# A change to a kernel

A Trainium2 kernel in raw Bass. Each change is traced through the code before it is run; then its result is given, and at the end why.

## The inputs

From the reference program:

~~~python
D_MODEL = 1024
BATCH = 1
SEQ = 256
DEPTH = 2
CTX_LEN = 256
GRID_W = 64
HEAD_DIM = 64
ROPE_THETA = 10000.0
QBLK = 128
EPS = 1e-6
A_HEADS = (D_MODEL // 2) // HEAD_DIM
A_KV_HEADS = A_HEADS // 4
A_WIDTH = A_HEADS * HEAD_DIM
B_WIDTH = D_MODEL - A_WIDTH
CONV_WIDTH = 31
AB_IN = A_WIDTH + 2 * A_KV_HEADS * HEAD_DIM + 2 * B_WIDTH
C_HEADS = (D_MODEL // 2) // HEAD_DIM
C_KV_HEADS = C_HEADS // 4
C_WIDTH = C_HEADS * HEAD_DIM
WINDOW = 128
D_WIDTH = D_MODEL - C_WIDTH
POOL_SIZES = (2, 4, 8, 16)
POOL_GROUP_WIDTH = D_WIDTH // len(POOL_SIZES)
CD_IN = C_WIDTH + 2 * C_KV_HEADS * HEAD_DIM + D_WIDTH
N_EXPERT_GROUPS = 4
EXPERTS_PER_GROUP = 8
N_EXPERTS = N_EXPERT_GROUPS * EXPERTS_PER_GROUP
TOP_K_INNER = 2
D_EXPERT = D_MODEL // 2
MOE_BLOCK = 128
NSA_HEADS = 8
NSA_KV_GROUPS = 1
NSA_HPG = NSA_HEADS // NSA_KV_GROUPS
SB_HEADS = 4
SB_HEAD_DIM = 128
ROPE_THETA_2 = 500000.0
ROT_DIM = HEAD_DIM // 4
CMP_BLOCK = 32
CMP_STRIDE = 16
CMP_HIDDEN = 256
SEL_BLOCK = 64
def setup_inputs(seed=0):
    out = dict(first_inputs(seed))
    for name, value in second_inputs(seed + 1).items():
        if name != "x":
            out[name + "_2"] = value
    return out
def setup_inputs(seed=0):
    import zlib
    import numpy as np
    out = dict(_drawn_inputs(seed))
    spreads = {}
    factors = {'ln1_g': 5.877,
     'q_norm_a': 8.0,
     'k_norm_a': 8.0,
     'conv_b': 13.86,
     'conv_ln_g': 18.039,
     'conv_ln_b': 18.31,
     'q_norm_c': 28.703,
     'k_norm_c': 26.235,
     'sink_c': 8.0,
     'pool_scale': 20.15,
     'rt_grp_b': 33.964,
     'rt_exp_b': 25.531,
     'ln2_g': 4.93,
     'norm_g_2': 2.929,
     'cmp_pe_2': 4.852}
    for name, (base, spread) in spreads.items():
        noise = np.random.default_rng([zlib.crc32(name.encode()), seed]).standard_normal(out[name].shape)
        drawn = base * np.exp(spread * noise) if base else spread * noise
        out[name] = jnp.asarray(drawn.astype(out[name].dtype))
    for name, factor in factors.items():
        out[name] = (out[name] * factor).astype(out[name].dtype)
    return out
~~~

## The kernel

This version passes the check below. Parts that the changes do not touch are left out, as marked.

~~~python
from contextlib import ExitStack
import concourse.bass as bass
from concourse import mybir
F32 = mybir.dt.float32
I32 = mybir.dt.int32
U32 = mybir.dt.uint32
ALU = mybir.AluOpType
ACT = mybir.ActivationFunctionType
AX_X = mybir.AxisListType.X
P = 128
D = 1024
KC = D // P
NX = 256
TG = 2
QT = NX // P
# ... lines 16 to 27 left out
NG, NE, DE = 4, 32, 512
EC = DE // P
RL = NG + NE
SLOTS = 64
# ... lines 32 to 40 left out
COL_SB = 512 + 6 * 64 + 24
COL_MG = COL_SB + 3 * 512
TWO_PI = 6.283185307179586
# ... lines 44 to 50 stand in the diff
          ("sink", HEADS), ("pool_scale", BC), ("rt_w", 2 * KC * RL), ("rt_b", 2 * RL)]
CONSTS = [("ident", P), ("headones", P), ("rot_a", P), ("swap", P), ("rot_b", P), ("dup0", P), ("dup1", P),
          ("tri_strict", P), ("negtri", P), ("trineg", P), ("band1", P), ("m01", P), ("iota", P),
          ("cos", NX), ("sin", NX), ("maskc", QT * NCMP), ("visc", QT * NCMP), ("invf", 1), ("eps", 1), ("fold", 2)]
LPARAMS = [("norm_g", 4 * KC), ("pe", 2 * (CB // 2)), ("w2", 2 * 2 * 64)]
# ... lines 56 to 61 left out
RING = 6
SLAB = 4096
def hybrid_program(nc, xT_in, params_in, consts_in, invcnt_in, lparams_in, pos_in, mod_w, w_in_ab, w_out_ab, w_in_cd,
                   w_out_cd, pool_w, ex_gate, ex_up, ex_down, w_in_2, cmp_w1, w_nsa_o, w_sb_o, w_out_2, w_ff1, w_ff2,
                   outT, y_rows):
    po, n_par = offsets(PARAMS)
    co, n_con = offsets(CONSTS)
    lo, n_lp = offsets(LPARAMS)
    ctx = ExitStack()
    with ctx:
        def sb(name, shape, dt=F32):
            return ctx.enter_context(nc.sbuf_tensor(name, shape, dt))
        def sem(name):
            return ctx.enter_context(nc.semaphore(name))
        ring = sb("ring", [P, RING, SLAB])
        xT = sb("xT", [P, TG, KC, NX])
        hT = sb("hT", [P, TG, KC, NX])
        cat = sb("cat", [P, 8, 512])
        sqb = sb("sqb", [P, 4, 512])
        E = sb("E", [P, 9216])
        par = sb("par", [P, n_par])
        con = sb("con", [P, n_con])
        lpar = sb("lpar", [P, n_lp])
        ones = sb("ones", [P, P])
        negones = sb("negones", [P, P])
        mneg = sb("mneg", [P, P])
        stdv = sb("stdv", [P, 512])
        modv = sb("modv", [P, 2, 48, 2])
        scale1 = sb("scale1", [P, 2, KC, 2])
        scale2 = sb("scale2", [P, 2, KC, 2])
        condv = sb("condv", [P, KC, 32])
        mrow = E[:, 6144:6656]
# ... lines 94 to 97 left out
        ps = ctx.enter_context(nc.psum_tensor("ps", [P, 8, 512], F32))
        def pc(name, a=0, n=None):
            at, w = po[name]
            return par[:, at + a:at + (w if n is None else a + n)]
        def cc(name):
            at, w = co[name]
            return con[:, at:at + w]
# ... lines 105 to 110 stand in the diff
        qk = e3(0, QKC, 512)
        kswap = E[:, 2560:3072]
        vtok = e3(3072, 4, P)
        GP = NX + 2 * HALO
        gpad = E[:, 3584:3584 + BC * TG * GP].rearrange("p (c g t) -> p c g t", c=BC, g=TG)
# ... lines 116 to 122 left out
        NTM = 4
# ... lines 124 to 133 left out
        lg = E[:, 8192:8336].rearrange("p (n r) -> p n r", n=NTM)
# ... lines 135 to 139 left out
        cum = e3(8496, 4, NE)
        M1 = e3(8624, 3, NTM * NE)
        gi8 = sb("gi8", [P, NTM, 8], U32)
        ei8 = sb("ei8", [P, NTM, 8], U32)
        slotf = sb("slotf", [P, NTM, 2])
        sloti = sb("sloti", [P, NTM * 2], I32)
# ... lines 146 to 162 left out
        trig = sb("trig", [P, 2, NX])
        cos2, sin2 = trig[:, 0, :], trig[:, 1, :]
# ... lines 165 to 179 left out
        cond_ready = sem("cond_ready")
        mod_mm = sem("mod_mm")
        mod_ev = sem("mod_ev")
        mod_fold = sem("mod_fold")
        mod_ready = sem("mod_ready")
        sq_ready = sem("sq_ready")
        ssq_mm = sem("ssq_mm")
        std_ready = sem("std_ready")
        rstd_ready = sem("rstd_ready")
        xn_ready = sem("xn_ready")
        h_ready = sem("h_ready")
# ... lines 191 to 222 left out
        out_mm = sem("out_mm")
        x_ready = sem("x_ready")
        dchain = sem("dve_chain")
# ... lines 226 to 235 left out
        for l in range(2):
# ... lines 237 to 239 left out
            moe[l]["w_in"] = [sem(f"w_in{r}_{l}") for r in range(RING)]
        stored_all = sem("stored_all")
        yg_in = [[sem(f"yg_in{l}{n}") for n in range(NTM if l == 0 else QT)] for l in range(2)]
# ... lines 243 to 245 left out
        mix_ready = sem("mix_ready")
        yt_mm = sem("yt_mm")
# ... lines 248 to 254 stand in the diff
        r2_ready = sem("r2_ready")
        cmp_mm = sem("cmp_mm")
# ... lines 257 to 271 left out
        wo_mm = sem("wo_mm")
# ... lines 273 to 276 left out
        xo_ready = sem("xo_ready")
# ... lines 278 to 282 left out
        spnop = sem("spnop")
# ... lines 284 to 288 left out
        MOD0 = 4
# ... lines 290 to 298 left out
        AB_IN, AB_OUT = MOD0, len(stream_a) - 2
        def mod_at(j):
            return j if j < MOD0 else j + 4
        NA, NB_ = len(stream_a), len(stream_b)
# ... lines 303 to 314 left out
        P2N, WON = 34, 16
# ... lines 316 to 339 left out
        def _(sp):
            sp.dma_start(con[:, :], consts_in).then_inc(inputs_in, 16)
            sp.dma_start(par[:, :], params_in).then_inc(inputs_in, 16)
            sp.dma_start(xT[:, :, :, :], xT_in).then_inc(inputs_in, 16)
            sp.dma_start(E[:, 0:NX].bitcast(I32), pos_in).then_inc(inputs_in, 16)
            def static_loads(stream, n0):
                for j, (src, shape, _used) in enumerate(stream):
                    n = n0 + j
                    if j >= RING:
                        s, v = stream[j - RING][2]
                        sp.wait_ge(s, v)
                    sp.dma_start(slab(n, shape), src).then_inc(slab_in[n % RING], 16)
                    if stream is stream_b and j == NB_ - 1:
                        sp.wait_ge(h_ready, 3 * KC)
                        sp.dma_start(invcnt, invcnt_in).then_inc(invcnt_ready, 16)
            def expert_stream(l, before):
                sems = moe[l]
                sp.wait_ge(plan_ready, l + 1)
                pairs = sp.value_load(blki[0:1, MAXB:MAXB + 1], min_val=1, max_val=MAXB // 2)
                for s, v in before:
                    sp.wait_ge(s, v)
                with sp.Fori(0, pairs) as i:
# ... lines 362 to 365 left out
                    for w in range(3):
                        if w < 2:
                            sp.wait_ge(sems["gu_mm"], 2 * i + w + 1)
                        else:
                            sp.wait_ge(sems["y_mm"], i + 1)
                        sp.sem_inc(spnop, 1)
                        for u in range(2):
                            src, shape = loads[u][w]
                            sp.dma_start(slab(2 * w + u, shape), src).then_inc(sems["w_in"][2 * w + u], 16)
                sp.wait_ge(sems["gu_mm"], 2 * pairs + 2)
                sp.sem_inc(spnop, 1)
                sp.wait_ge(sems["y_mm"], pairs + 1)
# ... lines 378 to 385 stand in the diff
                    if j < RING:
                        last = USED2 - 1 - (USED2 - 1 - j) % RING
                        sp.wait_ge(wo_mm, i * WON + KC + last - J_F2 + 1)
                    else:
                        s, per, v = slabs[j - RING][2]
# ... lines 391 to 402 stand in the diff
            return row.rearrange("p (g t) -> p g t", g=TG)
        def src_of(full, k):
            return xT[:, :, k, :] if full else xT[:, 0, k, :]
        def hsrc(full, k):
            return hT[:, :, k, :] if full else hT[:, 0, k, :]
# ... lines 408 to 414 left out
        def _(act):
            chain = [0]
            def link(ins):
                chain[0] += 1
# ... lines 419 to 441 stand in the diff
                act.activation(dst, src, func, **kw).then_inc(proj_ev, 1)
            def qsq(g, c, w):
# ... lines 444 to 446 left out
                act.activation(sqb[:, g % 2, 0:w], qk[:, c, 0:w], ACT.Square).then_inc(qsq_ready, 1)
            def qstd(g, w):
# ... lines 449 to 451 left out
                act.activation(sqb[:, 2 + g % 2, 0:w], ps[:, 5, 0:w], ACT.Sqrt, bias=eps, scale=1.0 / DH).then_inc(qstd_ready, 1)
# ... lines 453 to 458 left out
            def attend_pt(n, u, nblk):
                act.wait_ge(tr_mm, n + 1)
                act.activation(probT[:, u, 0:nblk, :], ps[:, 2 + u, 0:nblk * P].rearrange("p (b q) -> p b q", b=nblk),
                               ACT.Copy).then_inc(pt_ready, 1)
            proj_n = {"qk": {}}
# ... lines 464 to 479 stand in the diff
                    evac(base + c, qk[:, c, 0:wc], ps[:, c % 4, 0:wc])
                    proj_n["qk"][g0 + c] = base + c + 1
# ... lines 482 to 498 left out
                act.wait_ge(swap_mm, layer + 1)
                act.activation(kswap, ps[:, 6, :], ACT.Copy).then_inc(swap_ev, 1)
                units = attention_units(layer)
                for s in range(len(units) + 1):
                    if s < len(units):
# ... lines 504 to 509 left out
                        else:
                            attend_exp(n, u, [((0, 512), 0)], SC_A)
                            if layer == 1:
                                act.activation(es[:, u, :], pc("sink", h, 1), ACT.Exp, bias=nb[:, u, 0:1]).then_inc(sink_ready, 1)
                    if full and 1 <= s <= 24 - MOD0:
                        act.wait_ge(mod_mm, MOD0 + s)
                        act.activation(mrow, ps[:, 6, :], ACT.Copy).then_inc(mod_ev, 1)
# ... lines 517 to 524 left out
                if full:
                    act.wait_ge(cd_ready, 1)
                    for c in range(BC):
                        act.activation(sqb[:, c, :], cat[:, 4 + c, :], ACT.Square).then_inc(csq_ready, 1)
                    act.wait_ge(cvar_mm, 1)
                    act.activation(stdv[:, :], ps[:, 5, :], ACT.Sqrt, bias=eps, scale=1.0 / 512).then_inc(cstd_ready, 1)
                    for c in range(BC):
# ... lines 532 to 539 stand in the diff
                if h % 2 == 1 and last:
                    act.wait_ge(pv_mm, n + 1)
                    w = 512 if layer == 0 else NX
                    act.activation(cat[:, h // 2, 0:w], ps[:, 4 + (h // 2) % 2, 0:w], ACT.Copy).then_inc(o_ready, 1)
            def experts(l):
                nt = NTM if l == 0 else QT
                sems = moe[l]
                for q in range(2 * nt):
                    act.wait_ge(ht_mm, (0, 2 * NTM)[l] + q + 1)
                    act.activation(htok[:, q // 2, (q % 2) * 512:(q % 2) * 512 + 512], ps[:, 4 + q % 3, :], ACT.Copy).then_inc(ht_ev, 1)
# ... lines 550 to 555 left out
                act.sem_inc(sems["y_ready"], 1)
                act.sem_inc(sems["y_stored"], 16)
                def gathered(count):
                    act.wait_ge(sems["xg_mm"], count)
                    act.activation(xg, ps[:, 0:2, :].rearrange("p b (k s) -> p (b k) s", s=PAIR), ACT.Copy).then_inc(sems["xg_ready"], 1)
                gathered(1)
                with act.Fori(0, pairs) as i:
# ... lines 563 to 567 left out
                    act.activation(yb, ps[:, 6:8, :].rearrange("p a b -> p (a b)"), ACT.Copy).then_inc(sems["y_ready"], 1)
                    act.wait_ge(sems["y_ready"], i + 2)
                    act.dma_start(y_rows[bass.ds(i * PAIR, PAIR), :], yb).then_inc(sems["y_stored"], 16)
                act.wait_ge(sems["y_stored"], 16 * pairs + 16)
                act.sem_inc(stored_all, 1)
            block1(0)
            experts(0)
            block1(1)
# ... lines 576 to 585 stand in the diff
                for n in range(4):
                    ev2(n, qp[:, n, :], ps[:, n % 4, 0:NX]).then_inc(p2_ev, 1)
                for n in range(4, 7):
                    ev2(n, kv[:, n - 4, :], ps[:, n % 4, 0:NX]).then_inc(p2_ev, 1)
                ev2(7, vsw, ps[:, 3, 0:NX].rearrange("p (n d) -> p n d", n=QT))
                ev2(7, gates[:, :, :], ps[:, 3, NX:NX + 48].rearrange("p (n d) -> p n d", n=QT), ACT.Sigmoid).then_inc(p2_ev, 1)
                for n in range(8, 12):
                    ev2(n, sbq[:, n - 8, :], ps[:, n % 4, 0:NX], scale=SC_B).then_inc(p2_ev, 1)
# ... lines 594 to 600 left out
                act.activation(hcmp[:, :, :], ps[:, 6, 0:64].rearrange("p (v c) -> p v c", v=4), ACT.Copy).then_inc(cmp_ready, 1)
# ... lines 602 to 606 left out
                act.activation(scmp, scmp, ACT.Exp, scale=SC_A).then_inc(pce_ready, 1)
                act.wait_ge(pct_mm, i + 1)
                act.activation(pcT, ps[:, 4, :].rearrange("p (b q) -> p b q", b=4), ACT.Copy).then_inc(pct_ready, 1)
# ... lines 610 to 613 left out
                act.activation(spl, spl, ACT.Exp, scale=-1.0).then_inc(sb_act, 1)
                act.wait_ge(sb_act, 5 * i + 2)
                act.activation(spl, spl, ACT.Ln, bias=1.0).then_inc(sb_act, 1)
# ... lines 617 to 619 left out
                act.activation(osb, ps[:, 0:SBH, 0:NX], ACT.Copy).then_inc(sb_act, 1)
                for s in range(2 * HEADS + 2):
# ... lines 622 to 629 left out
                    if s >= 2 and (s - 2) % 4 == 3:
                        n, c = 40 + 16 * i + s - 2, (s - 2) // 4
                        act.wait_ge(pv_mm, n + 1)
                        act.activation(onsa[:, c, :], ps[:, 4 + c % 2, 0:NX], ACT.Copy).then_inc(o_ready, 1)
                def out_norm(c):
                    for m in range(KC):
                        act.wait_ge(wo_mm, WON + WON * i + KC * c + m + 1)
                        if m >= 4:
                            act.wait_ge(nss_mm, WON * i + KC * c + m - 3)
                        act.activation(yres[:, m, :], ps[:, m % 4, 0:NX], ACT.Copy)
                        act.activation(sqb[:, m % 4, 0:NX], ps[:, m % 4, 0:NX], ACT.Square).then_inc(nsq_ready, 1)
# ... lines 641 to 648 stand in the diff
                        act.wait_ge(ffh_ready, 32 * i + m - 3)
                    act.activation(sqb[:, m % 4, 0:NX], ps[:, m % 4, 0:NX], ACT.Relu).then_inc(f1_ev, 1)
# ... lines 651 to 654 left out
        def _(pe):
            def take_slab(n, shape):
                pe.wait_ge(slab_in[n % RING], 16 * (n // RING + 1))
                return slab(n, shape)
            def mm_chunk(out, w, m0, rhs, nk=KC, start=True, stop=True):
# ... lines 660 to 670 stand in the diff
                    pe.wait_ge(mod_ev, j)
                for k in range(KC):
                    q = k % 4
                    ins = pe.matmul(ps[32 * q:32 * q + 32, 6, :], condv[:, k, :], w[:, k, :], start=k < 4, stop=k >= 4)
                ins.then_inc(mod_mm, 1)
            def mod_columns(j):
                pe.wait_ge(mod_ev, j + 1)
                bank, at = (5, 8 * j) if j < MOD0 else (7, 8 * (j - MOD0))
                for m in range(4):
                    ins = pe.matmul(ps[:, bank, at + 2 * m:at + 2 * m + 2], mrow[:, m * P:m * P + P], cc("fold"), start=True, stop=True)
                ins.then_inc(mod_fold, 1)
            def qss(g, c, w):
# ... lines 683 to 685 left out
                pe.matmul(ps[:, 5, 0:w], cc("headones"), sqb[:, g % 2, 0:w], start=True, stop=True).then_inc(qss_mm, 1)
# ... lines 687 to 691 left out
            def block1(layer):
                full = layer == 0
# ... lines 694 to 699 stand in the diff
                        pe.wait_ge(proj_ev, base + n - 3)
                w = take_slab(n0, (KC, 512))
                wq = 512 if full else NX
                for c in range(QC):
                    mm_chunk(ps[:, c, 0:wq], w, c * P, lambda k: hsrc(full, k)).then_inc(proj_mm, 1)
                w = take_slab(n0 + 1, (KC, 512))
                bank_free(4)
                mm_chunk(ps[:, 0, :], w, 0, lambda k: hsrc(True, k)).then_inc(proj_mm, 1)
# ... lines 708 to 713 left out
                for n in range(8):
# ... lines 715 to 717 left out
                    if full or n < BC:
                        bank_free(6 + n)
                        mm_chunk(ps[:, (6 + n) % 4, 0:wq], w, (m % 4) * P, lambda k: hsrc(full, k)).then_inc(proj_mm, 1)
                    if n < QKC:
                        qss(g0 + n, n, 512 if n == QC else wq)
                    if 1 <= n <= QKC:
                        qrot(g0 + n - 1, n - 1)
                pe.wait_ge(rope_ready, g0 + QKC)
# ... lines 726 to 731 stand in the diff
                        n, h, kind = units[s]
                        if s >= 2:
# ... lines 734 to 755 left out
                    if s >= 2:
# ... lines 757 to 760 left out
                        if ch >= 2 and h % 2 == 0 and kind == 0:
                            pe.wait_ge(o_ready, 4 * layer + ch - 1)
# ... lines 763 to 773 left out
                if full:
                    mod_columns(23)
                    pe.wait_ge(conv_ready, 1)
                    for c in range(BC):
# ... lines 778 to 787 stand in the diff
                    pe.wait_ge(pool_ready, BC)
                    for g in range(BC):
                        ins = pe.matmul(ps[:, 6 + g // 2, (g % 2) * NX:(g % 2) * NX + NX], wp[:, g, :], pt_pool[:, g, :], start=True, stop=True)
# ... lines 791 to 804 stand in the diff
                    pe.wait_ge(pt_ready, n - 1)
                for b, (c0, c1) in enumerate(blocks):
                    ins = pe.transpose(ps[:, 2 + u, b * P:b * P + P], prob[:, u, c0:c1], ident)
                ins.then_inc(tr_mm, 1)
            def experts(l):
                nt = NTM if l == 0 else QT
                sems = moe[l]
                pe.wait_ge(h_ready, KC * (2 * l + 2))
# ... lines 813 to 820 left out
                for q in range(2 * nt):
                    if q >= 3:
                        pe.wait_ge(ht_ev, (0, 2 * NTM)[l] + q - 2)
# ... lines 824 to 835 left out
                pe.wait_ge(ht_ev, (2 * NTM, 2 * NTM + 2 * QT)[l])
                pairs = pe.value_load(blki[0:1, MAXB:MAXB + 1], min_val=1, max_val=MAXB // 2)
                pe.sem_inc(sems["gu_mm"], 2)
                pe.sem_inc(sems["y_mm"], 1)
# ... lines 840 to 873 left out
                for n in range(nt):
                    t = (0, NTM)[l] + n
                    pe.wait_ge(mix_ready, t + 1)
                    if n >= 2:
                        pe.wait_ge(x2_ready, t - 1)
# ... lines 879 to 890 stand in the diff
            experts(1)
            def layer2(i):
                call = 4 + 2 * i
                def take(j, shape):
                    pe.wait_ge(slab_in[j % RING], slab2_count(i, j))
# ... lines 896 to 898 left out
                pe.wait_ge(h_ready, KC * call + KC)
# ... lines 900 to 903 left out
                def chunks(n, j, count, width=512):
                    w = take(j, (KC, width))
                    for c in range(count):
                        bank_free(n + c)
                        mm_chunk(ps[:, (n + c) % 4, 0:NX], w, c * P, hn).then_inc(p2_mm, 1)
# ... lines 909 to 1017 left out
                for m in range(KC):
# ... lines 1019 to 1021 left out
                    mm_chunk(ps[:, m % 4, NX:512], ws, m * P, lambda k: osb[:, k, :], 4).then_inc(y2_mm, 1)
                def out_norm(c, chunk):
                    for m in range(KC + 1):
                        if m < KC:
                            if m >= 4:
                                pe.wait_ge(nsq_ready, WON * i + KC * c + m - 3)
                            chunk(m).then_inc(wo_mm, 1)
                        if m >= 1:
                            pe.wait_ge(nsq_ready, WON * i + KC * c + m)
                            pe.matmul(ps[:, 7, 0:NX], ones[:, :], sqb[:, (m - 1) % 4, 0:NX], start=m == 1, stop=m == KC).then_inc(nss_mm, 1)
# ... lines 1032 to 1035 left out
                pe.wait_ge(h_ready, KC * call + 2 * KC)
                for j in range(8):
                    w = take(J_F1 + j, (KC, 512))
                    for c in range(4):
                        m = 4 * j + c
                        if m >= 4:
                            pe.wait_ge(f1_ev, 32 * i + m - 3)
                        mm_chunk(ps[:, m % 4, 0:NX], w, c * P, hn).then_inc(f1_mm, 1)
                pe.wait_ge(ffh_ready, 32 * i + 32)
# ... lines 1045 to 1051 stand in the diff
        def _(dve):
            chain = [0]
            def link(ins):
                chain[0] += 1
                ins.then_inc(dchain, 1)
                dve.wait_ge(dchain, chain[0])
            def step(ins, back):
                chain[0] += 1
                ins.then_inc(dchain, 1)
# ... lines 1061 to 1073 stand in the diff
            dve.memset(negones[:, :], -1.0)
            dve.memset(pcp[:, :, :, :], 0.0)
# ... lines 1076 to 1082 stand in the diff
            link(dve.tensor_scalar(kf, kf, MAGIC, None, ALU.add))
            link(dve.tensor_scalar(kf, kf, MAGIC, None, ALU.subtract))
            for part in (C1, C2, C3):
                link(dve.scalar_tensor_tensor(ang, kf, -part, ang, ALU.mult, ALU.add))
            link(dve.tensor_scalar(cos2, ang, TWO_PI / 4, None, ALU.add))
            link(dve.tensor_scalar(kf, cos2, TWO_PI / 2, -TWO_PI, ALU.is_gt, ALU.mult))
            link(dve.tensor_tensor(cos2, cos2, kf, ALU.add))
            link(dve.tensor_scalar(cos2, cos2, 3.1415925, -3.1415925, ALU.min, ALU.max))
            dve.tensor_scalar(sin2, ang, 3.1415925, -3.1415925, ALU.min, ALU.max).then_inc(trig_ready, 1)
            def mod_bias(l, m0, m1, bank, at):
                n = m1 - m0
                bias = pc("mod_b", 48 * l + m0, n).unsqueeze(2).broadcast_to([P, n, 2])
                return dve.tensor_tensor(modv[:, l, m0:m1, :], ps[:, bank, at:at + 2 * n].rearrange("p (m c) -> p m c", c=2), bias, ALU.add)
            def mod_scale(dst, l, at, gain):
# ... lines 1097 to 1105 stand in the diff
            def modulation_rest():
                dve.wait_ge(mod_fold, 24)
                mod_bias(0, 4 * MOD0, 48, 7, 0)
                link(mod_bias(1, 0, 48, 7, 2 * (48 - 4 * MOD0)))
                mod_scale(scale2, 0, 32, "ln2_g")
                mod_scale(scale1, 1, 8, "ln1_g")
                mod_scale(scale2, 1, 32, "ln2_g").then_inc(mod_ready, 1)
            def qk_norm(g, c, w, gain):
# ... lines 1114 to 1116 left out
                dve.scalar_tensor_tensor(qk[:, c, 0:w], qk[:, c, 0:w], gain, r[:, 0:w], ALU.mult, ALU.mult).then_inc(qn_ready, 1)
# ... lines 1118 to 1121 left out
                dve.tensor_tensor(qk[:, c, 0:NX], qk[:, c, 0:NX], r[:, 0:NX], ALU.add).then_inc(rope_ready, 1)
# ... lines 1123 to 1133 left out
            def unit_max(n, u, views, sc):
                dve.wait_ge(sc_mm, n + 1)
                w = views.shape[1]
                return dve.tensor_reduce(mx[:, u, 0:w], views, AX_X, ALU.max), w
            def block1(layer):
                full = layer == 0
# ... lines 1140 to 1145 stand in the diff
                    qk_norm(g0 + c, c, 512 if c == QC else w, pc(("qn_a", "qn_c")[layer] if c < QC else ("kn_a", "kn_c")[layer]))
                taps = iter(())
# ... lines 1148 to 1184 left out
                if full:
# ... lines 1186 to 1189 left out
                    dve.sem_inc(conv_ready, 1)
# ... lines 1191 to 1196 left out
                    for c in range(BC):
                        dve.tensor_tensor(cat[:, 4 + c, :], cat[:, 4 + c, :], stdv[:, :], ALU.mult).then_inc(cn_ready, 1)
# ... lines 1199 to 1203 left out
                for m in range(KC):
                    dve.wait_ge(out_mm, KC * layer + m + 1)
# ... lines 1206 to 1208 left out
                    ins.then_inc(x_ready, 1)
                norm(2 * layer + 1, full)
            def pool_windows(base):
                dve.wait_ge(invcnt_ready, 16)
                for c in range(BC):
# ... lines 1214 to 1225 left out
                    dve.tensor_tensor(pt_pool[:, c, :], pt_pool[:, c, :], upad[:, c, PPAD:PPAD + NX], ALU.subtract).then_inc(pool_ready, 1)
            def experts(l):
# ... lines 1228 to 1247 left out
                dve.tensor_tensor(rsc[:, 2, 0:nt], em8[:, 0:nt, 1], em8[:, 0:nt, 0], ALU.subtract).then_inc(gmax_ready, 1)
# ... lines 1249 to 1251 left out
                dve.tensor_tensor(M1[:, 2, 0:nt * NE], M1[:, 0, 0:nt * NE], M1[:, 1, 0:nt * NE], ALU.add).then_inc(m_ready, 1)
# ... lines 1253 to 1258 left out
                link(dve.tensor_scalar(cum[:, 0, :], cnt, 0.0, None, ALU.is_gt))
                for q in range(1, nt * P // SLOTS):
                    link(dve.scalar_tensor_tensor(cum[:, 0, :], cnt, float(SLOTS * q), cum[:, 0, :], ALU.is_gt, ALU.add))
                cur = cum[:, 0, :]
                for q in range(5):
                    nxt, s = cum[:, 1 + q % 2, :], 1 << q
# ... lines 1265 to 1278 stand in the diff
                link(dve.tensor_reduce(blkf[0:1, 0:MAXB], blk_cmp, AX_X, ALU.add))
                link(dve.tensor_scalar(blkf[0:1, 0:MAXB], blkf[0:1, 0:MAXB], float(NE - 1), None, ALU.min))
                link(dve.tensor_scalar(blkf[0:1, MAXB:MAXB + 1], cur[0:1, NE - 1:NE], 0.5, None, ALU.mult))
                link(dve.tensor_scalar(blk_cmp[:, 0, 0:MAXB // 2], iota[0:1, 0:MAXB // 2], blkf[0:1, MAXB:MAXB + 1], None, ALU.is_lt))
                link(dve.tensor_reduce(blkf[0:1, MAXB + 1:MAXB + 2], blk_cmp[:, 0, 0:MAXB // 2], AX_X, ALU.add))
                link(dve.tensor_copy(blki[0:1, MAXB:MAXB + 1], blkf[0:1, MAXB + 1:MAXB + 2]))
# ... lines 1285 to 1290 stand in the diff
                    for n in range(nt):
                        dve.tensor_scalar(sel[:, n, :], iota, slotf[:, n, 0:1], None, ALU.is_equal).then_inc(sems["moe_chain"], 1)
                    dve.wait_ge(sems["moe_chain"], count + nt)
                    for n in range(nt):
                        dve.scalar_tensor_tensor(sel[:, n, :], iota, slotf[:, n, 1:2], sel[:, n, :], ALU.is_equal, ALU.add).then_inc(
                            sems["moe_chain"], 1)
                    dve.wait_ge(sems["moe_chain"], count + 2 * nt)
                    dve.tensor_scalar(slotf[:, 0:nt, :], slotf[:, 0:nt, :], float(PAIR), None, ALU.subtract).then_inc(sems["sel_ready"], 1)
# ... lines 1299 to 1310 left out
                dve.sem_inc(sel_over, 1)
                for n in range(nt + 1):
                    if n < nt:
                        dve.wait_ge(yg_in[l][n], 32)
                        link(dve.tensor_scalar(yg[:, n, 0, :], yg[:, n, 0, :], wts[:, n, 0:1], None, ALU.mult))
                        dve.scalar_tensor_tensor(yg[:, n, 0, :], yg[:, n, 1, :], wts[:, n, 1:2], yg[:, n, 0, :], ALU.mult, ALU.add).then_inc(mix_ready, 1)
                    if n >= 1:
                        m, t = n - 1, (0, NTM)[l] + n - 1
                        dve.wait_ge(yt_mm, t + 1)
                        for k in range(KC):
                            x = xT[:, m // 2, k, (m % 2) * P:(m % 2) * P + P]
# ... lines 1322 to 1334 stand in the diff
                def link2(ins):
# ... lines 1336 to 1342 stand in the diff
                    src, dst = (qp[:, c, :], qr[:, c, :]) if c < 4 else (kv[:, c - 3, :], kv[:, c - 3, :])
                    dve.tensor_tensor(t, ps[:, 4 + c // 2, (c % 2) * NX:(c % 2) * NX + NX], sin2, ALU.mult)
                    link2(dve.tensor_tensor(dst, src, cos2, ALU.mult))
                    dve.tensor_tensor(dst, dst, t, ALU.add).then_inc(r2_ready, 1)
# ... lines 1347 to 1372 left out
                dve.tensor_tensor(rows_c, rows_c, cst[:, 0, :].unsqueeze(2).broadcast_to([P, QT * HEADS, NCMP]), ALU.subtract).then_inc(pcn_ready, 1)
# ... lines 1374 to 1394 left out
                dve.tensor_tensor(zs, zs, ps[:, 4:8, 0:384], ALU.add).then_inc(sb_dve, 1)
# ... lines 1396 to 1411 left out
                for m in range(KC):
                    dve.wait_ge(y2_mm, KC * i + m + 1)
                    dve.tensor_tensor(mg[:, m, :], mg[:, m, :], ps[:, m % 4, 0:NX], ALU.mult)
                    link2(dve.tensor_tensor(mg[:, KC + m, :], mg[:, KC + m, :], ps[:, m % 4, NX:512], ALU.mult))
                    dve.tensor_tensor(mixT[:, m, :], mg[:, m, :], mg[:, KC + m, :], ALU.add).then_inc(mix2_ready, 1)
                def out_norm(c):
                    dve.wait_ge(nstd_ready, 2 * i + c + 1)
                    link2(dve.reciprocal(stdv[:, 0:NX], stdv[:, 0:NX]))
                    for k in range(KC):
# ... lines 1421 to 1427 stand in the diff
                    dve.tensor_tensor(ffh[:, m, :], r, r, ALU.mult).then_inc(ffh_ready, 1)
                out_norm(1)
                assert chain2[0] == LINKS2, chain2[0]
# ... lines 1431 to 1433 left out
        def _(pool):
# ... lines 1435 to 1438 left out
            with pool.Fori(pairs, MAXB // 2 + 1) as i:
                pool.dma_start(y_rows[bass.ds(i * PAIR, PAIR), :], zrows).then_inc(tail_stored, 16)
            tail = pool.value_load(blki[0:1, MAXB + 1:MAXB + 2], min_val=1, max_val=MAXB // 2)
            pool.wait_ge(tail_stored, 16 * tail)
            pool.sem_inc(zrows_ready, 1)
            for l in range(2):
                pool.wait_ge(stored_all, l + 1)
                pool.wait_ge(sel_over, l + 1)
                for n in range(NTM if l == 0 else QT):
                    for k in range(2):
                        pool.indirect_dma_start(out=yg[:, n, k, :], out_offset=None, in_=y_rows,
                                                in_offset=bass.IndirectOffsetOnAxis(ap=sloti[:, 2 * n + k:2 * n + k + 1], axis=0)).then_inc(yg_in[l][n], 16)
def constants():
# ... lines 1452 to 1481 left out
    ang = np.concatenate([(tok // 64).astype(np.float32)[:, None] * inv, (tok % 64).astype(np.float32)[:, None] * inv], axis=1)
# ... lines 1483 to 1499 left out
def kernel(**inputs):
# ... lines 1501 to 1511 left out
    rt_w = np.concatenate([a["rt_grp_w"], a["rt_exp_w"]], axis=2)
# ... lines 1513 to 1523 left out
    layer = {
# ... lines 1525 to 1546 left out
~~~

## The check

Each version is built for the chip and then run in the instruction-level simulator with its race detector on. The run must end, and the outputs must be finite and agree with the reference within bounds. A version can fail by a data race, a semaphore race, a deadlock, NaN or inf, wrong values, a read of memory that it has not written, or a refusal by the build. The simulator fills memory that was never written with NaN and refuses most reads of bytes that still belong to an earlier tile.

## Change 1, to the kernel above

~~~diff
--- before.py
+++ after.py
@@ -44,7 +44,7 @@
 C1 = 6.28125
 C2 = 0.0019350051879882812
 C3 = TWO_PI - C1 - C2
-LINKS2 = 90
+LINKS2 = 91
 MAGIC = 12582912.0
 PARAMS = [("cond", 2 * KC), ("mod_b", 2 * 48), ("ln1_g", 2 * KC), ("ln2_g", 2 * KC), ("qn_a", 1), ("kn_a", 1),
           ("conv_w", BC * TAPS), ("conv_b", BC), ("cln_g", BC), ("cln_b", BC), ("qn_c", 1), ("kn_c", 1),
@@ -105,6 +105,8 @@
         def lp(name, a, n):
             at, w = lo[name]
             return lpar[:, at + a:at + a + n]
+        lpars = par[:, po["rt_w"][0]:po["rt_w"][0] + 2 * n_lp]
+        assert po["rt_w"][0] + 2 * n_lp <= n_par
         ident = cc("ident")
         def e3(at, a, b):
             return E[:, at:at + a * b].rearrange("p (a b) -> p a b", a=a)
@@ -248,7 +250,7 @@
         x2_ready = sem("x2_ready")
         trig_done = sem("trig_done")
         trig_ready = sem("trig_ready")
-        lpar_in = sem("lpar_in")
+        lpars_in = sem("lpars_in")
         p2_mm = sem("p2_mm")
         p2_ev = sem("p2_ev")
         r2_mm = sem("r2_mm")
@@ -378,8 +380,11 @@
                 sp.sem_inc(spnop, 1)
             static_loads(stream_a, 0)
             expert_stream(0, [stream_a[NA - RING + r][2] for r in range(RING)])
+            sp.wait_ge(yg_in[0][NTM - 1], 32)
             static_loads(stream_b, NA)
             expert_stream(1, [stream_b[NB_ - RING + r][2] for r in range(RING)])
+            sp.wait_ge(yg_in[1][QT - 1], 32)
+            sp.dma_start(lpars.rearrange("p (a n) -> p a n", a=2), lparams_in.rearrange("a p n -> p a n")).then_inc(lpars_in, 16)
             with sp.Fori(0, 2) as i:
                 slabs = layer_slabs(i)
                 for j, (src, shape, _used) in enumerate(slabs):
@@ -391,12 +396,7 @@
                         sp.wait_ge(s, i * per + v)
                     sp.sem_inc(spnop, 1)
                     sp.dma_start(slab(j, shape), src).then_inc(slab_in[j % RING], 16)
-                    if j == RING - 1:
-                        sp.wait_ge(x2_ready, 6)
-                        sp.wait_ge(xo_ready, i * 2 * KC + 1)
-                        sp.sem_inc(spnop, 1)
-                        sp.dma_start(lpar[:, :], lparams_in[bass.ds(i, 1), :, :].rearrange("a p n -> p (a n)")).then_inc(lpar_in, 16)
-            sp.wait_ge(xo_ready, 2 * 2 * KC + 1)
+            sp.wait_ge(xo_ready, 2 * 2 * KC + KC)
             sp.dma_start(outT, xT[:, 0, :, :]).then_inc(out_stored, 16)
             sp.wait_ge(out_stored, 16)
         def g2(row):
@@ -419,23 +419,22 @@
                 ins.then_inc(achain, 1)
                 act.wait_ge(achain, chain[0])
             eps = cc("eps")
-            def norm(call, full, scale, shift):
+            def norm_stats(call, full, ready):
                 if not (isinstance(call, int) and call == 0):
                     act.wait_ge(h_ready, call * KC)
                 for k in range(KC):
+                    ready(k)
                     if k >= 4:
                         act.wait_ge(ssq_mm, call * KC + k - 3)
                     act.activation(sq_of(full, k), src_of(full, k), ACT.Square).then_inc(sq_ready, 1)
                 act.wait_ge(ssq_mm, call * KC + KC)
                 w = 512 if full else NX
                 act.activation(stdv[:, 0:w], ps[:, 7, 0:w], ACT.Sqrt, bias=eps, scale=1.0 / D).then_inc(std_ready, 1)
+            def modulate(call, full, scale, shift):
                 for k in range(KC):
                     act.wait_ge(xn_ready, call * KC + k + 1)
                     for g in range(TG if full else 1):
-                        kw = dict(scale=scale(k, g))
-                        if shift is not None:
-                            kw["bias"] = shift(k, g)
-                        ins = act.activation(hT[:, g, k, :], hT[:, g, k, :], ACT.Identity, **kw)
+                        ins = act.activation(hT[:, g, k, :], hT[:, g, k, :], ACT.Identity, scale=scale(k, g), bias=shift(k, g))
                     ins.then_inc(h_ready, 1)
             def evac(n, dst, src, func=ACT.Copy, **kw):
                 act.wait_ge(proj_mm, n + 1)
@@ -464,16 +463,24 @@
             act.wait_ge(inputs_in, 16 * n_in)
             act.wait_ge(setup_done, 1)
             act.activation(condv[:, :, 0:2], pc("cond").rearrange("p (k c) -> p k c", c=2), ACT.Silu).then_inc(cond_ready, 1)
-            act.wait_ge(trig_ready, 1)
-            act.activation(sin2, sin2, ACT.Sin)
-            act.activation(cos2, cos2, ACT.Sin).then_inc(trig_done, 1)
+            def trig():
+                act.wait_ge(trig_ready, 1)
+                act.activation(sin2, sin2, ACT.Sin)
+                act.activation(cos2, cos2, ACT.Sin).then_inc(trig_done, 1)
             def block1(layer):
                 base, g0 = (0, 0) if layer == 0 else (14, 5)
                 full = layer == 0
-                act.wait_ge(mod_ready, layer + 1)
-                if layer:
+                if full:
+                    norm_stats(0, True, lambda k: None)
+                    for j in range(MOD0):
+                        act.wait_ge(mod_mm, j + 1)
+                        act.activation(mrow, ps[:, 6, :], ACT.Copy).then_inc(mod_ev, 1)
+                    trig()
+                    act.wait_ge(mod_ready, 1)
+                else:
                     act.wait_ge(x2_ready, NTM)
-                norm(2 * layer, True, lambda k, g: scale1[:, layer, k, g:g + 1], lambda k, g: modv[:, layer, k, g:g + 1])
+                    norm_stats(2, True, lambda k: None)
+                modulate(2 * layer, True, lambda k, g: scale1[:, layer, k, g:g + 1], lambda k, g: modv[:, layer, k, g:g + 1])
                 w = 512 if full else NX
                 for c in range(QKC):
                     wc = 512 if c == QC else w
@@ -532,8 +539,9 @@
                         act.wait_ge(cn_ready, c + 1)
                         act.activation(cat[:, 4 + c, :], cat[:, 4 + c, :], ACT.Silu, scale=pc("cln_g", c, 1),
                                        bias=pc("cln_b", c, 1)).then_inc(bx_ready, 1)
-                act.wait_ge(x_ready, KC * (layer + 1))
-                norm(2 * layer + 1, full, lambda k, g: scale2[:, layer, k, g:g + 1], lambda k, g: modv[:, layer, 24 + k, g:g + 1])
+                norm_stats(2 * layer + 1, full, lambda k: act.wait_ge(x_ready, KC * layer + k + 1))
+                act.wait_ge(mod_ready, 2)
+                modulate(2 * layer + 1, full, lambda k, g: scale2[:, layer, k, g:g + 1], lambda k, g: modv[:, layer, 24 + k, g:g + 1])
             def head_out(unit, layer):
                 n, h, kind = unit
                 last = kind == 2 if layer == 0 else kind == 1
@@ -576,10 +584,8 @@
             experts(1)
             def layer2(i):
                 call = 4 + 2 * i
-                act.wait_ge(lpar_in, 16 * i + 16)
                 act.wait_ge(x2_ready, 6)
-                act.wait_ge(xo_ready, 2 * KC * i + 1)
-                norm(call, False, lambda k, g: lp("norm_g", k, 1), None)
+                norm_stats(call, False, lambda k: act.wait_ge(xo_ready, 2 * KC * i + k + 1))
                 def ev2(n, dst, src, func=ACT.Copy, **kw):
                     act.wait_ge(p2_mm, P2N * i + n + 1)
                     return act.activation(dst, src, func, **kw)
@@ -641,8 +647,7 @@
                     act.wait_ge(nss_mm, WON * i + KC * c + KC)
                     act.activation(stdv[:, 0:NX], ps[:, 7, 0:NX], ACT.Sqrt, bias=eps, scale=1.0 / D).then_inc(nstd_ready, 1)
                 out_norm(0)
-                act.wait_ge(xo_ready, 2 * KC * i + 1 + KC)
-                norm(call + 1, False, lambda k, g: lp("norm_g", 2 * KC + k, 1), None)
+                norm_stats(call + 1, False, lambda k: act.wait_ge(xo_ready, 2 * KC * i + KC + k + 1))
                 for m in range(FF // P):
                     act.wait_ge(f1_mm, 32 * i + m + 1)
                     if m >= 4:
@@ -660,11 +665,13 @@
                 for k in range(nk):
                     ins = pe.matmul(out, w[:, k, m0:m0 + P], rhs(k), start=start and k == 0, stop=stop and k == nk - 1)
                 return ins
+            def square_sum(call, full, k):
+                w = 512 if full else NX
+                pe.wait_ge(sq_ready, KC * call + k + 1)
+                pe.matmul(ps[:, 7, 0:w], ones[:, :], sqb[:, k % 4, 0:w], start=k == 0, stop=k == KC - 1).then_inc(ssq_mm, 1)
             def norm(call, full):
-                w = 512 if full else NX
                 for k in range(KC):
-                    pe.wait_ge(sq_ready, KC * call + k + 1)
-                    pe.matmul(ps[:, 7, 0:w], ones[:, :], sqb[:, k % 4, 0:w], start=k == 0, stop=k == KC - 1).then_inc(ssq_mm, 1)
+                    square_sum(call, full, k)
             def mod_sum(j):
                 w = take_slab(mod_at(j), (KC, 512))
                 if j:
@@ -694,6 +701,11 @@
                 base, g0 = (0, 0) if full else (14, 5)
                 n0 = AB_IN if full else NA
                 norm(2 * layer, True)
+                if full:
+                    pe.wait_ge(cond_ready, 1)
+                    for j in range(MOD0):
+                        mod_sum(j)
+                        mod_columns(j)
                 pe.wait_ge(h_ready, KC * (2 * layer + 1))
                 def bank_free(n):
                     if n >= 4:
@@ -726,6 +738,11 @@
                 pe.matmul(ps[:, 6, :], cc("swap"), qk[:, QC, :], start=True, stop=True).then_inc(swap_mm, 1)
                 pe.wait_ge(swap_ev, layer + 1)
                 pe.wait_ge(proj_ev, base + (14 if full else 10))
+                ow = AB_OUT if full else NA + 4
+                def heads_first(m0, m1):
+                    w = take_slab(ow, (KC, 512))
+                    for m in range(m0, m1):
+                        mm_chunk(ps[:, m, 0:wq], w, m * P, lambda k: cat[:, k, 0:wq], 4, stop=False)
                 units = attention_units(layer)
                 for s in range(len(units) + 2):
                     if s < len(units):
@@ -778,10 +795,12 @@
                         ins = pe.matmul(ps[:, 6, :], ones[:, :], cat[:, 4 + c, :], start=c == 0, stop=c == BC - 1)
                     ins.then_inc(cmu_mm, 1)
                     pe.wait_ge(o_ready, 4)
+                    heads_first(0, 2)
                     for c in range(BC):
                         pe.wait_ge(csq_ready, c + 1)
                         ins = pe.matmul(ps[:, 5, :], ones[:, :], sqb[:, c, :], start=c == 0, stop=c == BC - 1)
                     ins.then_inc(cvar_mm, 1)
+                    heads_first(2, 4)
                     pe.wait_ge(bx_ready, BC)
                 else:
                     wp = take_slab(n0 + 3, (BC, P))
@@ -791,14 +810,18 @@
                     ins.then_inc(pool_mm, 1)
                     pe.wait_ge(px_ready, 1)
                 pe.wait_ge(o_ready, 4 * layer + 4)
-                ow = AB_OUT if full else NA + 4
                 for m in range(KC):
                     if m % 4 == 0:
                         w = take_slab(ow + m // 4, (KC, 512))
                     if m >= 4:
                         pe.wait_ge(x_ready, KC * layer + m - 3)
-                    mm_chunk(ps[:, m % 4, 0:wq], w, (m % 4) * P, lambda k: cat[:, k, 0:wq]).then_inc(out_mm, 1)
-                norm(2 * layer + 1, full)
+                    for k in range(4 if full and m < 4 else 0, KC):
+                        ins = pe.matmul(ps[:, m % 4, 0:wq], w[:, k, (m % 4) * P:(m % 4) * P + P], cat[:, k, 0:wq], start=k == 0, stop=k == KC - 1)
+                    ins.then_inc(out_mm, 1)
+                    if m >= 2:
+                        square_sum(2 * layer + 1, full, m - 2)
+                for k in (6, 7):
+                    square_sum(2 * layer + 1, full, k)
             def transposes(n, u, blocks, again):
                 pe.wait_ge(pn_ready, n + 1)
                 if again:
@@ -879,12 +902,9 @@
                     for k in range(KC):
                         ins = pe.transpose(ps[:, 2 * (n % 2) + k // 4, (k % 4) * P:(k % 4 + 1) * P], yg[:, n, 0, k * P:(k + 1) * P], ident)
                     ins.then_inc(yt_mm, 1)
+            pe.sem_inc(wo_mm, WON)
             pe.wait_ge(inputs_in, 16 * n_in)
             pe.wait_ge(setup_done, 2)
-            pe.wait_ge(cond_ready, 1)
-            for j in range(MOD0):
-                mod_sum(j)
-                mod_columns(j)
             block1(0)
             experts(0)
             block1(1)
@@ -1045,7 +1065,6 @@
                 out_norm(1, lambda m: mm_chunk(ps[:, m % 4, 0:NX], take(J_F2 + m, (32, P)), 0, lambda k: ffh[:, k, :], 32))
             pe.wait_ge(trig_done, 1)
             pe.wait_ge(x2_ready, 6)
-            pe.sem_inc(wo_mm, WON)
             with pe.Fori(0, 2) as i:
                 layer2(i)
         @block.vector
@@ -1061,13 +1080,16 @@
                 if chain[0] > back:
                     dve.wait_ge(dchain, chain[0] - back)
             iota = cc("iota")
-            def norm(call, full):
+            def norm(call, full, gain=None):
                 w = 512 if full else NX
                 dve.wait_ge(std_ready, call + 1)
                 dve.reciprocal(stdv[:, 0:w], stdv[:, 0:w]).then_inc(rstd_ready, 1)
                 dve.wait_ge(rstd_ready, call + 1)
                 for k in range(KC):
-                    dve.tensor_tensor(hsrc(full, k), src_of(full, k), g2(stdv[:, :]) if full else stdv[:, 0:NX], ALU.mult).then_inc(xn_ready, 1)
+                    if gain is None:
+                        dve.tensor_tensor(hsrc(full, k), src_of(full, k), g2(stdv[:, :]) if full else stdv[:, 0:NX], ALU.mult).then_inc(xn_ready, 1)
+                    else:
+                        dve.scalar_tensor_tensor(hT[:, 0, k, :], xT[:, 0, k, :], gain(k), stdv[:, 0:NX], ALU.mult, ALU.mult).then_inc(h_ready, 1)
             dve.memset(condv[:, :, :], 0.0)
             dve.memset(gpad, 0.0).then_inc(setup_done, 1)
             dve.memset(ones[:, :], 1.0)
@@ -1076,7 +1098,7 @@
             dve.memset(vblk[:, :, :], 0.0)
             dve.wait_ge(inputs_in, 16 * n_in)
             dve.tensor_scalar(mneg[:, :], cc("m01"), 1.0, -NEG, ALU.subtract, ALU.mult).then_inc(setup_done, 1)
-            ang, kf = sqb[:, 0, 0:NX], sqb[:, 1, 0:NX]
+            ang, kf = E[:, NX:2 * NX], E[:, 2 * NX:3 * NX]
             link(dve.tensor_copy(ang, E[:, 0:NX].bitcast(I32)))
             link(dve.tensor_scalar(ang, ang, cc("invf"), None, ALU.mult))
             link(dve.tensor_scalar(kf, ang, 1.0 / TWO_PI, None, ALU.mult))
@@ -1097,9 +1119,6 @@
                 g = pc(gain, KC * l, KC).unsqueeze(2).broadcast_to([P, KC, 2])
                 return dve.scalar_tensor_tensor(dst[:, l, :, :], modv[:, l, at:at + KC, :], 1.0, g, ALU.add, ALU.mult)
             def modulation_first():
-                for j in range(MOD0):
-                    dve.wait_ge(mod_mm, j + 1)
-                    dve.tensor_copy(mrow, ps[:, 6, :]).then_inc(mod_ev, 1)
                 dve.wait_ge(mod_fold, MOD0)
                 link(mod_bias(0, 0, 4 * MOD0, 5, 0))
                 mod_scale(scale1, 0, 8, "ln1_g").then_inc(mod_ready, 1)
@@ -1140,6 +1159,8 @@
                 base, g0 = (0, 0) if full else (14, 5)
                 w = 512 if full else NX
                 norm(2 * layer, True)
+                if full:
+                    modulation_first()
                 if not full:
                     dve.memset(upad, 0.0).then_inc(setup_done, 1)
                 for c in range(QKC):
@@ -1265,14 +1286,6 @@
                     link(dve.tensor_copy(nxt[:, 0:s], cur[:, 0:s]))
                     link(dve.tensor_tensor(nxt[:, s:NE], cur[:, s:NE], cur[:, 0:NE - s], ALU.add))
                     cur = nxt
-                link(dve.tensor_tensor(cum[:, 3, :], cur, cum[:, 0, :], ALU.subtract))
-                for n in range(nt):
-                    link(dve.scalar_tensor_tensor(lg[:, n, 0:NE], cum[:, 3, :], float(SLOTS), ps[:, 1, n * NE:(n + 1) * NE], ALU.mult, ALU.add))
-                for k in range(2):
-                    mk = M1[:, k, 0:nt * NE].rearrange("p (n e) -> p n e", n=nt)
-                    link(dve.tensor_tensor(mk, mk, lg[:, 0:nt, 0:NE], ALU.mult))
-                    link(dve.tensor_reduce(slotf[:, 0:nt, k], mk, AX_X, ALU.add))
-                link(dve.tensor_copy(sloti[:, 0:2 * nt].rearrange("p (n k) -> p n k", k=2), slotf[:, 0:nt, :]))
                 ends = cur[0:1, :].unsqueeze(1).broadcast_to([1, MAXB, NE])
                 blocks = iota[0:1, 0:MAXB].unsqueeze(2).broadcast_to([1, MAXB, NE])
                 link(dve.tensor_tensor(blk_cmp, ends, blocks, ALU.is_le))
@@ -1285,6 +1298,14 @@
                 link(dve.tensor_scalar(blkf[0:1, MAXB + 1:MAXB + 2], blkf[0:1, MAXB + 1:MAXB + 2], -1.0, float(MAXB // 2 + 1), ALU.mult, ALU.add))
                 link(dve.tensor_copy(blki[0:1, MAXB + 1:MAXB + 2], blkf[0:1, MAXB + 1:MAXB + 2]))
                 dve.tensor_copy(blki[0:1, 0:MAXB], blkf[0:1, 0:MAXB]).then_inc(plan_ready, 1)
+                link(dve.tensor_tensor(cum[:, 3, :], cur, cum[:, 0, :], ALU.subtract))
+                for n in range(nt):
+                    link(dve.scalar_tensor_tensor(lg[:, n, 0:NE], cum[:, 3, :], float(SLOTS), ps[:, 1, n * NE:(n + 1) * NE], ALU.mult, ALU.add))
+                for k in range(2):
+                    mk = M1[:, k, 0:nt * NE].rearrange("p (n e) -> p n e", n=nt)
+                    link(dve.tensor_tensor(mk, mk, lg[:, 0:nt, 0:NE], ALU.mult))
+                    link(dve.tensor_reduce(slotf[:, 0:nt, k], mk, AX_X, ALU.add))
+                link(dve.tensor_copy(sloti[:, 0:2 * nt].rearrange("p (n k) -> p n k", k=2), slotf[:, 0:nt, :]))
                 dve.wait_ge(plan_ready, l + 1)
                 pairs = dve.value_load(blki[0:1, MAXB:MAXB + 1], min_val=1, max_val=MAXB // 2)
                 def build(count):
@@ -1322,13 +1343,12 @@
                             ins = dve.scalar_tensor_tensor(x, ps[:, 2 * (m % 2) + k // 4, (k % 4) * P:(k % 4 + 1) * P], modv[:, l, 40 + k, m // 2:m // 2 + 1], x,
                                                            ALU.mult, ALU.add)
                         ins.then_inc(x2_ready, 1)
-            modulation_first()
             block1(0)
             experts(0)
             block1(1)
             experts(1)
             dve.wait_ge(x2_ready, 6)
-            dve.sem_inc(xo_ready, 1)
+            dve.sem_inc(xo_ready, KC)
             def layer2(i):
                 call = 4 + 2 * i
                 chain2 = [0]
@@ -1336,7 +1356,9 @@
                     chain2[0] += 1
                     ins.then_inc(d2chain, 1)
                     dve.wait_ge(d2chain, LINKS2 * i + chain2[0])
-                norm(call, False)
+                dve.wait_ge(lpars_in, 16)
+                link2(dve.tensor_copy(lpar[:, :], lpars[:, bass.ds(i * n_lp, n_lp)]))
+                norm(call, False, lambda k: lp("norm_g", k, 1))
                 for c in range(6):
                     dve.wait_ge(r2_mm, 10 * i + c // 2 * 2 + 2)
                     t = sqb[:, 3, (c % 2) * NX:(c % 2) * NX + NX]
@@ -1421,7 +1443,7 @@
                         link2(dve.scalar_tensor_tensor(yres[:, k, :], yres[:, k, :], lp("norm_g", (2 * c + 1) * KC + k, 1), stdv[:, 0:NX], ALU.mult, ALU.mult))
                         dve.tensor_tensor(xT[:, 0, k, :], xT[:, 0, k, :], yres[:, k, :], ALU.add).then_inc(xo_ready, 1)
                 out_norm(0)
-                norm(call + 1, False)
+                norm(call + 1, False, lambda k: lp("norm_g", 2 * KC + k, 1))
                 for m in range(FF // P):
                     dve.wait_ge(f1_ev, 32 * i + m + 1)
                     r = sqb[:, m % 4, 0:NX]
~~~

### Trace

1. Hunks in order:
- LINKS2 goes 90 to 91.
- `lpars` is a view of `par` from `rt_w`.
- `lpar_in` becomes `lpars_in`.
- SP gains two `yg_in` waits and one parameter DMA, loses the per-iteration DMA, and its final `xo_ready` wait changes.
- ACT `norm` splits into `norm_stats` and `modulate`. ACT takes over the `mrow` evacuations and runs `trig` later.
- ACT per-chunk waits on `x_ready` and `xo_ready`.
- PE gets `square_sum`, the first modulation sums inside `block1`, `heads_first` on banks 0-3, square sums inside the output loop, and an earlier `wo_mm` increment.
- DVE `norm` takes a gain and increments `h_ready`. Trig scratch moves from `sqb` to `E`. `modulation_first` moves. The slot computation moves behind `plan_ready`. `xo_ready` is seeded with KC. `lpar` is filled by a copy.

2. Size of `lpars`: n_lp = 4*8 + 2*16 + 2*2*64 = 320, so two layers take 640 columns. `rt_w` is 2*8*36 = 576 and `rt_b`, the last parameter, is 72, giving 648. The assert holds with 8 to spare, and only router parameters are overwritten.

3. Does the parameter DMA overwrite router weights still in use? SP waits `yg_in[1][QT - 1]` at 32. Both gathers of that tile add 16 each, and Pool issues them after `stored_all` 2 and `sel_over` 2. `sel_over` follows the DVE routing, and `stored_all` follows the PE products that needed it. All readers in experts(1) are finished. The full count means landed data, as the Trainium skill's DMA page states.

4. `yg_in[0][NTM - 1]` before `stream_b`: does it close a cycle? The gathers need experts(0), whose slabs come from `expert_stream(0)`, already issued. Nothing there needs `stream_b`. No cycle.

5. `lpar` copy: `dve.wait_ge(lpars_in, 16)`, then a linked copy at offset 0 or 320, both fp32 SBUF. It adds one link2, and no other printed link2 is added, so 91 agrees. In trip 1 the copy overwrites values that iteration 0 read. DVE's own reads end in `out_norm(1)` with linked instructions; PE reads precede `nstd_ready`, which DVE awaited. New readers on PE come after `h_ready`, which follows the copy. Hidden uses of the old `lpar_in` name cannot be seen.

6. Startup, ACT: inputs, `setup_done`, `condv`, then eight squares. Square k=4 needs `ssq_mm` 1; PE has `ones` because it waits `setup_done` 2. Then PE takes `cond_ready`, `mod_sum(0)`, and waits `mod_ev` 1 in `mod_columns(0)`; ACT gives it after `mod_mm` 1. ACT's `mrow` write for j=1 waits `mod_mm` 2, issued after the `mod_columns(0)` reads; the Trainium skill's TensorE page says matmuls complete in program order. For j=3, `mod_fold` reaches 4 and DVE proceeds.

7. DVE meanwhile: `trig_ready`, `norm(0)` on `std_ready` 1, then `modulation_first` on `mod_fold` 4, then `mod_ready` 1. ACT passes `trig_ready` and `mod_ready` and modulates eight chunks. PE waits `h_ready` 8. Bank 5 is read by DVE before `mod_ready`, so `qss` on bank 5 comes later. The chain is acyclic.

8. Trig scratch: `ang` is E 256..511 and `kf` 512..767. Positions sit at 0..255, `gpad` at 3584..5871, `mrow` at 6144..6655. The first `qk` write is ACT's evacuation, after its `trig_ready` wait. The old place, `sqb`, would now collide with the early squares; the move removes that.

9. `heads_first`: slab AB_OUT = 28 is loaded once slab 22 is used, a modulation slab finished by `mod_columns(23)`. Banks 0-1 held scores and banks 2-3 transposes; `o_ready` 4 implies the last PV, hence `pt_ready` and the reads before it. `cat` chunks 0-3 are complete. Banks 0-3 open with start at k=0 and stop False; `cvar` goes to bank 5, so no start flag clears them. The final loop adds k = 4..7 with start False for m<4. For m=4, bank 0 is restarted after `x_ready` 1. Layer 1 runs k=0..7 with no head start. Slab 28 is released by `out_mm`, after both uses.

10. Output loop square sums: m=2 waits square 0, which needs `x_ready` 1 from `out_mm` 1. ACT square 4 needs the first sum, made at m=2. At m=7 the sum is k=5, needing `out_mm` 6. The tail handles 6 and 7, eight in all. Could bank 7 still be read by `modulation_rest`? The x update uses the gate at `modv` 16.., computed by `modulation_rest`, so its reads precede `x_ready`. In layer 1, bank 7 held the pool product, fenced by `px_ready`. `sqb` slots 0-3 are free since `cvar_mm` in layer 0, and since the PE work before `out_mm` 9 in layer 1.

11. `mod_ready` 2 is now awaited before the layer 0 second modulate; DVE reached it before the x update. Layer 1 inherits this.

12. `xo_ready`: seed 8. Iteration 0 takes 8 in each `out_norm`: 16, then 24. ACT call 5 waits 8+k+1; iteration 1 call 6 waits 16+k+1; the final total is 40, SP's new wait. `stdv` is rewritten only after all eight squares, so after DVE's last scaled read.

13. `h_ready` now comes from DVE in layer 2. Calls 0-3 bring 32 from ACT; DVE begins after `std_ready` 5, which ACT gives after seeing 32. Call 5 on ACT waits 40 from DVE. Values never mix between engines. The gain form has two SBUF tensors and a [P,1] scalar, legal on VectorE.

14. `wo_mm` seeded early with 16: SP's waits on it for the first RING slabs of iteration 0 are at most 16. Are the ring slots free? `expert_stream(1)` ends by awaiting `gu_mm` 2*pairs+2 and `y_mm` pairs+1. For its first RING slabs iteration 1 waits up to 32, reached by the last F2 chunk. ACT's waits start at WON+1, above the seed.

15. Slot computation after `plan_ready`: bank 1 is read later. PE writes banks 0-1 for `xg` only after `sel_ready`, which follows it on DVE; `htok` uses banks 4-6. Does `blk_cmp`, now written earlier, destroy `M1` or `cum`? Its address is left out. It reads `cur` in `cum` while being written, so it cannot cover that; above `M1` start 8624 only 592 words of E remain, while 48 blocks times 32 (1024/64 + 32, inferred) is 1536. `sloti` reaches Pool behind `sel_over`.

16. No fault follows from the printed lines. The riskiest new access is the bank 7 square sum inside the output loop, closed by `x_ready` through the gate dependence; next is `lpars` over router weights, closed by the `yg_in` wait. The forecast is a pass, with some doubt from the hidden aliases.

Verdict before the run: it passes the check (chance of passing: 84 in 100).

### Result

The version passed the check.

## Why change 1 passed

A near version failed with a data race:

~~~text
RaceCondition: Single-core race (core 0)
WRITE(sqb) without proper synchronization with prior op WRITE(sqb) which is DVE instruction #8, but this WRITE is only synchronized with DVE instructions through #2.
Prior Instruction I-5798 : DVE TensorCopy out=[dt.float32@sqb_set:[[2048, 128], [1, 256]]] in=[dt.int32@E_set:[[9216, 128], [1, 256]]]  update:S[dve_chain]++1
Current Instruction I-585 : ACT Activation out=[dt.float32@sqb_set:[[2048, 128], [1, 512]]] in=[dt.float32@xT_set:[[4096, 128], [2048, 2], [1, 256]], 0, 1, 0] func=ActivationFunctionType.Square  update:S[sq_ready]++1
~~~

From that version to this one:

~~~diff
--- before.py
+++ after.py
@@ -1099,5 +1099,5 @@
             dve.wait_ge(inputs_in, 16 * n_in)
             dve.tensor_scalar(mneg[:, :], cc("m01"), 1.0, -NEG, ALU.subtract, ALU.mult).then_inc(setup_done, 1)
-            ang, kf = sqb[:, 0, 0:NX], sqb[:, 1, 0:NX]
+            ang, kf = E[:, NX:2 * NX], E[:, 2 * NX:3 * NX]
             link(dve.tensor_copy(ang, E[:, 0:NX].bitcast(I32)))
             link(dve.tensor_scalar(ang, ang, cc("invf"), None, ALU.mult))
~~~

The change starts ACT's `norm_stats(0, ...)` squares into `sqb` before ACT waits on `trig_ready`. The angle scratch of DVE used to lie in `sqb[:, 0, 0:NX]` and `sqb[:, 1, 0:NX]`. In the old kernel ACT met `act.wait_ge(trig_ready, 1)`, and then `mod_ready`, before its first square, so the overlap was ordered. Now only `inputs_in` and `setup_done` 1 come first.

The near version kept the scratch in `sqb`. Its message pairs the DVE TensorCopy from `E` (DVE instruction #8) with ACT's first Square and says ACT is synchronized only through #2. That fits `dve.memset(gpad, 0.0).then_inc(setup_done, 1)`, the second DVE instruction.

The line that keeps this version right is `ang, kf = E[:, NX:2 * NX], E[:, 2 * NX:3 * NX]`. Columns 256 to 767 miss the positions in 0 to 255, `gpad` from 3584 and `mrow` at 6144 to 6655. They do overlap `qk`, but ACT's first `qk` evacuation follows `trig()`. The `link` waits order the scratch operations, and `trig_ready` is raised by the last one, which reads `ang`.

The deciding rule, from the message and code, is that two engines' writes to the same bytes need a wait reaching the earlier write.

The trace in hindsight. The forecast was right. Step 8 decided it: it placed `ang` at 256 to 511 and `kf` at 512 to 767, and saw that `sqb` "would now collide with the early squares". Recounts agree: 320 and 640 columns against 648, one `link2` more (90 to 91; the full count includes left-out lines), `xo_ready` 8, 24 and 40, `wo_mm` 16 and 32.

Steps 9, 10 and 14 rest partly on left-out lines: the score banks, the gate operand and the stream tables. Step 15 is the weakest: the `blk_cmp` address and 48 blocks were inferred, and its argument protects `cur`, not `cum[:, 0, :]`. The pass settles these doubts for the simulator; the chip was not run.

To carry over. When an engine's first writes to a shared scratch buffer are moved ahead of a wait, find every other engine's earlier use of those bytes and check which remaining wait reaches it. If the scratch is moved instead, check its new columns against their next writer.
